# A change to a kernel

A Trainium2 kernel in raw Bass. Each change is traced through the code before it is run; then its result is given, and at the end why.

## The inputs

From the reference program:

~~~python
D_MODEL = 1024
BATCH = 1
SEQ = 512
DEPTH = 2
DEC_BATCH = 8
DEC_SEQ = 16
PAST_LEN = 256
CHUNK = 64
HEAD_DIM = 64
N_MLSTM_HEADS = 4
N_ATT_HEADS = 8
N_POOL_GROUPS = 4
POOL_GROUP_DIM = 64
POOL_WINDOWS = (2, 4, 8, 16)
POOL_HIST = 15
D_MLSTM = N_MLSTM_HEADS * HEAD_DIM
D_ATT = N_ATT_HEADS * HEAD_DIM
D_POOL = N_POOL_GROUPS * POOL_GROUP_DIM
D_MIX = D_MLSTM + D_ATT + D_POOL
N_IDX_HEADS = 4
D_IDX = 64
TOPK_MAX = 256
IDX_QBLK = 32
N_BUCKETS = 32
MAX_DISTANCE = 128
D_FF = 2816
N_EXPERTS = 8
TOP_K = 2
D_FF_EXPERT = 1408
N_DENSE = (DEPTH + 1) // 2
N_MOE = DEPTH // 2
D_IN = 4 * D_MLSTM + 2 * N_MLSTM_HEADS + 3 * D_ATT + N_IDX_HEADS * D_IDX + D_IDX + N_IDX_HEADS + D_POOL
FORGET_BIAS = 3.0
EPS = 1e-6
kernel_name = 'hybrid_streaming_mlstm_dsa_pool_step'
_drawn_inputs = setup_inputs
def setup_inputs(seed: int = 0) -> dict:
    key = jax.random.key(seed)
    keys = list(jax.random.split(key, 40))
    counter = [0]
    def nrm(shape, scale=1.0):
        k = keys[counter[0]]
        counter[0] += 1
        return jax.random.normal(k, shape, jnp.float32) * scale
    D = D_MODEL
    inputs = {
        'x_prompt': nrm((BATCH, SEQ, D)),
        'x_sample': nrm((DEC_BATCH, DEC_SEQ, D)),
        'c_prompt': nrm((BATCH, D)),
        'c_sample': nrm((DEC_BATCH, D)),
        'cache_k': nrm((DEPTH, DEC_BATCH, PAST_LEN, N_ATT_HEADS, HEAD_DIM)),
        'cache_v': nrm((DEPTH, DEC_BATCH, PAST_LEN, N_ATT_HEADS, HEAD_DIM)),
        'cache_kidx': nrm((DEPTH, DEC_BATCH, PAST_LEN, D_IDX)),
        'state_C': nrm((DEPTH, DEC_BATCH, N_MLSTM_HEADS, HEAD_DIM, HEAD_DIM), 0.5),
        'state_n': nrm((DEPTH, DEC_BATCH, N_MLSTM_HEADS, HEAD_DIM)),
        'state_m': nrm((DEPTH, DEC_BATCH, N_MLSTM_HEADS)),
        'state_pool': nrm((DEPTH, DEC_BATCH, POOL_HIST, D_POOL)),
        'rel_bias': nrm((N_BUCKETS, N_ATT_HEADS), 0.5),
        'norm_g': 1.0 + nrm((DEPTH, 2, D), 0.02),
        'w_ada': nrm((DEPTH, D, 6 * D), 0.5 * D ** -0.5),
        'b_ada': nrm((DEPTH, 6 * D), 0.02),
        'w_in': nrm((DEPTH, D, D_IN), D ** -0.5),
        'b_gates': jnp.concatenate([nrm((DEPTH, N_MLSTM_HEADS), 0.1),
                                    FORGET_BIAS + nrm((DEPTH, N_MLSTM_HEADS), 0.1)], axis=-1),
        'w_pool': nrm((DEPTH, N_POOL_GROUPS, POOL_GROUP_DIM, POOL_GROUP_DIM), POOL_GROUP_DIM ** -0.5),
        'pool_scale': 1.0 + nrm((DEPTH, D_POOL), 0.02),
        'w_out': nrm((DEPTH, D_MIX, D), D_MIX ** -0.5),
        'w1': nrm((N_DENSE, D, D_FF), D ** -0.5),
        'w3': nrm((N_DENSE, D, D_FF), D ** -0.5),
        'w2': nrm((N_DENSE, D_FF, D), D_FF ** -0.5),
        'w_router': nrm((N_MOE, D, N_EXPERTS), D ** -0.5),
        'b_router': nrm((N_MOE, N_EXPERTS), 0.01),
        'we1': nrm((N_MOE, N_EXPERTS, D, D_FF_EXPERT), D ** -0.5),
        'we3': nrm((N_MOE, N_EXPERTS, D, D_FF_EXPERT), D ** -0.5),
        'we2': nrm((N_MOE, N_EXPERTS, D_FF_EXPERT, D), D_FF_EXPERT ** -0.5),
        'final_g': 1.0 + nrm((D,), 0.02),
    }
    return inputs
def setup_inputs(seed=0):
    import zlib
    import numpy as np
    out = dict(_drawn_inputs(seed))
    spreads = {}
    factors = {'pool_scale': 4.941, 'b_router': 5.067, 'final_g': 2.933}
    for name, (base, spread) in spreads.items():
        noise = np.random.default_rng([zlib.crc32(name.encode()), seed]).standard_normal(out[name].shape)
        drawn = base * np.exp(spread * noise) if base else spread * noise
        out[name] = __import__('jax').numpy.asarray(drawn.astype(out[name].dtype))
    for name, factor in factors.items():
        out[name] = (out[name] * factor).astype(out[name].dtype)
    return out
~~~

## The kernel

This version passes the check below. Parts that the changes do not touch are left out, as marked.

~~~python
import math
from contextlib import ExitStack
import numpy as np
import concourse.bass as bass
from concourse import mybir
P = 128
D = 1024
KD = D // P
TP = 512
NB, TS = 8, 16
T = TP + NB * TS
NT = T // P
NTP = TP // P
DEPTH = 2
PAST = 256
NH, HD = 8, 64
NPAIR = NH // 2
MH = 4
# ... lines 19 to 35 left out
SCALE = HD ** -0.5
# ... lines 37 to 41 left out
NSLOT = 4
# ... lines 43 to 77 left out
def shape_constants():
# ... lines 79 to 83 left out
    c["causal"] = np.stack([caus, np.where(own, caus, NEG)], 1).astype(np.float32)
    c["batch_of"] = (p[:, None] // TS == np.arange(NB)).astype(np.float32)
# ... lines 86 to 93 left out
    half, exact = NBUK // 2, NBUK // 4
# ... lines 95 to 113 left out
    def add(self, name, n=1):
# ... lines 115 to 118 left out
        if self.i is None or name not in self.step:
# ... lines 120 to 134 left out
def z_units():
    out, b = [], 0
    for q, chunk in enumerate(Z_CHUNKS):
# ... lines 138 to 151 left out
def build(nc, a, c, o, d):
# ... lines 153 to 160 left out
    with ctx:
# ... lines 162 to 165 left out
        def along(ap, axis, n):
            u = ap.unsqueeze(axis)
            s = list(u.shape)
            s[axis] = n
            return u.broadcast_to(s)
        XT = sb("residual_t", [P, KD, T])
        MOD = sb("modulation_t", [P, DEPTH, 6 * KD, 1 + NB])
        VEC = sb("vectors_t", [P, 2 * P])
        ident = sb("ident", [P, P])
        ones = sb("ones", [P, P])
        minus_ones = sb("minus_ones", [MH, P])
        causal = sb("causal", [P, 2, P])
        batch_of = sb("batch_of", [P, NB])
# ... lines 179 to 195 left out
        scratch_memory = nc.sbuf_tensor("scratch", [P, SCRATCH], F32)
# ... lines 197 to 200 left out
        WR = ring_memory.__enter__()
# ... lines 202 to 206 left out
        def carver(t):
            at = [0]
            def carve(*shape, parts=P):
                n = int(np.prod(shape))
                v = t[0:parts, at[0]:at[0] + n]
# ... lines 212 to 225 left out
        MQ, MK = r(2, T), r(2, T)
# ... lines 227 to 229 left out
        MVA = r(NT, MH, HD + 1)
# ... lines 231 to 247 left out
        XIN, CIN, ROWS = r(NT, D), r(D, parts=1 + NB), r(2, P)
        BROW, BUK, RBT = r(NH, NREL), r(NREL, parts=NBUK), r(NH, parts=NBUK)
        M0, BG = VEC[0:MH, 144:144 + NB], VEC[0:MH, 152:154]
        g = carver(REG)
        IGP, LFP, LF0, BC, restart = (g(PADS, parts=MH) for _ in range(5))
        CH, DC, DCX = g(2, 12, parts=MH), g(12, parts=MH), g(MH, 12, parts=MH)
        RW = carver(REG)(3, T, parts=MH)
        tail = [carver(WR[:, s, KD * 256:]) for s in range(NSLOT)]
        AR, ML, MT = (tail[s](PADS, parts=MH) for s in range(3))
        TOK, DEC = tail[0](NT, 4, MH), tail[1](MH, 12)
        RLP = carver(PUP[:, :, :].rearrange("p k t -> p (k t)"))(2, TP)
# ... lines 259 to 265 stand in the diff
        CS = m(NB, MH, HD, parts=HD + 1)
# ... lines 267 to 272 stand in the diff
        BH, PT = g(4, TP), g(2, 2, 4, P)
        MXR, NMR, SUMR, PROMPT_ROWS = g(2, 2), g(2, 2), g(2, 2), g(2, 256)
        LG = [WR[:, 0:2, KD * 256:KD * 256 + TP], WR[:, 2:4, KD * 256:KD * 256 + TP],
              HTf[:, 4 * D:4 * D + 2 * TP].rearrange("p (h t) -> p h t", h=2)]
        h = carver(HTf)
        KVS = [h(2, 2, NH * HD), h(2, 2, NH * HD)]
        QB = h(NB, NPAIR, 2 * TS)
        for flat in (MQ_MK, MVA_MO):
# ... lines 281 to 290 left out
        PO, PHI, WP = h(2, T), h(2, P, parts=NB * HIST), h(2, HD)
# ... lines 292 to 301 left out
        BRB, WRT, BEFORE, PNUM, TOKF = g(NE), g(KD, 32), g(P), g(MOST_PASSES + 1, parts=1), g(NT)
# ... lines 303 to 306 left out
        CNT, NPASS, CUM, OFF, ETAB = g(NE), g(NE), g(NE), g(NE), g(MOST_PASSES + 1, NE, parts=1)
        ETABF, TRIPSF = g(MOST_PASSES + 1, parts=1), g(1, parts=1)
# ... lines 309 to 352 left out
        PS = ctx.enter_context(nc.psum_tensor("banks", [P, 8, 512], F32))
        for_act, for_dve = sem("banks_for_act"), sem("banks_for_dve")
        act_drained, dve_drained = sem("act_drained"), sem("dve_drained")
# ... lines 356 to 371 left out
        max_rows_ready, decays_log_ready, decays_ready = sem("max_rows_ready"), sem("decays_log_ready"), sem("decays_ready")
        pool_rows_ready = sem("pool_rows_ready")
        intra_ready, key_weights_ready, h_ready, state_ready = sem("intra_ready"), sem("key_weights_ready"), sem("h_ready"), sem("state_ready")
# ... lines 375 to 412 left out
        before = [1] * ADA_FIRST
# ... lines 414 to 429 left out
        tiles = lambda t: slice(t * P, (t + 1) * P)
# ... lines 431 to 453 left out
        def _(sp):
            n = Tally()
            slots = Tally()
            def chunk(parts):
# ... lines 458 to 462 left out
                for dst, src in parts(WR[:, q % NSLOT, :]):
# ... lines 464 to 466 left out
            def cols(w, spans):
                total = sum(s[1] for s in spans)
                def parts(slot):
# ... lines 470 to 699 left out
        def _(pe):
            n = Tally()
            holder = [None] * 8
            signals = {"act": (for_act, act_drained), "dve": (for_dve, dve_drained)}
# ... lines 704 to 706 left out
            def take(s, inc=1):
                wait(s, n.add(s.name, inc))
            def claim(*banks):
                for b in banks:
                    if holder[b]:
                        wait(*holder[b])
                        holder[b] = None
            def hand(ins, who, *banks):
                ready, drained = signals[who]
                ins.then_inc(ready, 1)
                done = (drained, n.add(drained.name))
                for b in banks:
                    holder[b] = done
                return done
            def mm(out, lhsT, rhs, first, last):
                return nc.tensor.matmul(out, lhsT, rhs, start=first, stop=last)
            def tr(out, in_):
                k = in_.shape[0]
                return nc.tensor.transpose(out, in_, ident[0:k, 0:k])
            def product(out, x, y, first, last):
                ins = mm(out, x[0], y[0], first, False)
                mm(out, x[0], y[1], False, False)
                return ins, mm(out, x[1], y[0], False, last)
            def fill(bank, count=1):
                for _ in range(count):
                    mm(PS[:, bank, :], FILL_X, FILL_Y, True, True)
# ... lines 733 to 747 left out
            for k in range(KD):
                b = 2 * (k % 4)
                claim(b)
                for t in range(NTP):
                    ins = tr(PS[:, b, tiles(t)], XIN[:, t, tiles(k)])
                hand(ins, "act", b)
                claim(b + 1)
                hand(tr(PS[:, b + 1, 0:P], XIN[:, NTP, tiles(k)]), "dve", b + 1)
            claim(0)
            tr(PS[:, 0, 0:P], ROWS[:, 0, :])
            k = KD + 2 * DEPTH
            hand(tr(PS[:, 0, P:P + k], ROWS[0:k, 1, :]), "dve", 0)
            claim(1)
            wait(silu_c_ready, 1)
            for k in range(KD):
                ins = tr(PS[:, 1, k * (1 + NB):(k + 1) * (1 + NB)], CIN[:, tiles(k)])
            hand(ins, "act", 1)
            for hd in range(NH):
                b = 2 + 2 * (hd % 3)
                claim(b, b + 1)
                row = RBT[:, hd:hd + 1].broadcast_to([NBUK, P])
                mm(PS[:, b, :], row, BUK[:, 0:512], True, True)
                hand(mm(PS[:, b + 1, 0:NREL - 512], row, BUK[:, 512:NREL], True, True), "act", b, b + 1)
# ... lines 771 to 774 left out
            def ada_products(bank=None):
# ... lines 776 to 780 left out
                for turn_of in range(2):
                    for g in range(4):
                        k = 2 * g + turn_of
                        ins = mm(PS[32 * g:32 * (g + 1), bank, 0:256], CT9[:, k, :], Wa[:, k, :], turn_of == 0, turn_of == 1)
# ... lines 785 to 789 left out
            def ada_turn(rows, bank=None):
# ... lines 791 to 796 left out
                for j in range(2):
                    ins = mm(PS[:, bank, j * (1 + NB):(j + 1) * (1 + NB)], rows[:, half, tiles(j)], SUM4[:, :], True, True)
# ... lines 799 to 811 left out
            ada(ADA_ROWS, ADA_FIRST)
            stage("ada")
            def norm():
                claim(5)
                for k in (0, 4):
                    take(squares_summed)
                    for t in range(NT):
                        ins = mm(PS[:, 5, t:t + 1], HT[:, k, tiles(t)], ones[:, 0:1], k == t == 0, k == 4 and t == NT - 1)
# ... lines 820 to 822 left out
                mm(PS[:, 6, :], ones[:, :], DIAG[:, 0:NTP, :].rearrange("p t j -> p (t j)"), True, True)
                hand(mm(PS[:, 7, 0:P], ones[:, :], DIAG[:, NTP, :], True, True), "dve", 6, 7)
            for l in range(DEPTH):
                norm()
                def gate_rows(banks, parts, ts):
                    claim(*banks)
                    for b, part in zip(banks, parts):
                        for t in ts:
                            ins = tr(PS[0:MH, b, tiles(t % NTP)], SM[:, t, part])
                    hand(ins, "dve", *banks)
                def gate_columns():
                    take(gates_ready)
                    claim(4)
                    for t in range(NT):
                        for i, row in enumerate((RW[:, 0, :], RW[:, 1, :], RW[:, 2, :], AR[:, 0:T])):
                            at = (t * 4 + i) * MH
                            ins = tr(PS[:, 4, at:at + MH], row[:, tiles(t)])
                    take(decay_rows_ready)
                    hand(mm(PS[:, 4, 96:96 + 12 * MH], ones[0:MH, :], DCX[:, :, :].rearrange("p h c -> p (h c)"),
                            True, True), "act", 4)
                def index_unit(t, j):
# ... lines 844 to 847 left out
                    if t < NTP:
                        w = P * (t + 1)
                        ins = mm(PS[:, b, 0:w], IQ[at, pair, tiles(t)], IK[at, 0:w], True, True)
                    else:
                        for s in range(NB):
                            ins = mm(PS[:, b, 0:KEYS_S], QM[at, pair, s, :], KIT[at, s, :], s == 0, s == NB - 1)
# ... lines 854 to 897 left out
                                                 [x[:, k, tiles(part)] for x in (ZH, ZL)], [x[:, k, cols] for x in Wf],
                                                 k == 0, k == KD - 1)
                            if k == 0:
                                free_weights(begin)
                        evicted[name] = hand(ins, who, *banks)
                for s, x in enumerate(Z_DMAS_BEFORE[l]):
                    n.count[weights_in[s].name] = 16 * (x + sum(dmas for c, dmas in enumerate(Z_DMAS) if (q + c) % NSLOT == s))
# ... lines 905 to 916 stand in the diff
                        at = slice(half * HD, (half + 1) * HD)
                        ins = mm(PS[:, 1 + half, tiles(pair)], MK[at, pair, tiles(t)], MQ[at, pair, tiles(t)], True, True)
# ... lines 919 to 924 stand in the diff
                        take(masked_q_ready)
                    else:
                        take(state_ready)
                    for hd in range(MH):
                        pair, half = divmod(hd, 2)
                        at = slice(half * HD, (half + 1) * HD)
                        out = PS[:, 4 + half, pair * (HD + 1):(pair + 1) * (HD + 1)]
                        if sample:
                            for b in range(NB):
                                ins = mm(out, MQM[at, pair, b, :], CTS[at, b, pair, :], b == 0, b == NB - 1)
# ... lines 935 to 955 stand in the diff
                        for hd in range(MH):
                            ins = mm(PS[0:HD + 1, 7, hd * HD:(hd + 1) * HD], MVA[:, t, hd, :], KW[:, hd, :], True, True)
                        hand(ins, "dve", 7)
                    claim(6)
                    take(h_ready)
                    for pair in range(2):
                        ins = tr(PS[:, 6, tiles(pair)], HTM[:, tiles(pair)])
                    hand(ins, "act", 6)
                    if t < NTP:
                        claim(7)
                        take(decays_ready)
                        for pair in range(2):
                            ins = tr(PS[:, 7, pair * (HD + 1):(pair + 1) * (HD + 1)],
                                     CPR[:, 2 * pair:2 * pair + 2, :].rearrange("p h k -> p (h k)"))
                        hand(ins, "act", 7)
                    if t == 2:
                        wait(state_in, STATE_INS * (l + 1))
                        for first in (0, 3, 6):
                            b0 = 4 + first // 3
                            claim(b0)
                            for b in range(first, min(first + 3, NB)):
                                for pair in range(2):
                                    at = ((b - first) * 2 + pair) * (HD + 1)
                                    ins = tr(PS[:, b0, at:at + HD + 1],
                                             CS[:, b, 2 * pair:2 * pair + 2, :].rearrange("p h k -> p (h k)"))
# ... lines 981 to 983 left out
                for g in range(4):
                    claim(g)
                    for j in range(4):
                        ins = tr(PS[:, g, tiles(j)], KIC[:, 4 * g + j, :, :].rearrange("p w d -> p (w d)"))
# ... lines 988 to 991 left out
                ada(ADA_ROWS, ADA_LATER[l]["index"])
# ... lines 993 to 995 left out
                for u in range(PAIR_UNITS + 3):
                    if u < PAIR_UNITS:
# ... lines 998 to 1001 left out
                        for half in range(2):
                            at = slice(half * HD, (half + 1) * HD)
                            ins = mm(PS[:, b + half, 0:w], AQ[at, pair, tiles(t)], AK[at, pair, 0:w], True, True)
# ... lines 1005 to 1011 left out
                    if 0 <= v < PAIR_UNITS:
# ... lines 1013 to 1015 left out
                        for half in range(2):
                            for j in range(t + 1):
                                ins = tr(PS[:, 4 + half, tiles(j)], LG[v % 3][:, half, tiles(j)])
# ... lines 1019 to 1021 left out
                    if v >= 0:
# ... lines 1023 to 1027 left out
                        for j in range(t + 1):
                            for half in range(2):
                                hd = 2 * pair + half
                                ins = mm(PS[half * HD:(half + 1) * HD, b, tiles(t)], AV[:, j, hd * HD:(hd + 1) * HD],
# ... lines 1032 to 1042 left out
                def turn_keys(u):
                    take(kv_in[u % KV_PLACES], 48)
                    claim(0, 1)
                    for kt in range(2):
                        for pair in range(NPAIR):
                            ins = tr(PS[:, kt, tiles(pair)], KVS[u % KV_PLACES][:, 0, kt, tiles(pair)])
# ... lines 1049 to 1051 left out
                for u in range(NB + 2):
                    v = u - 2
                    if v >= 0:
# ... lines 1055 to 1058 left out
                        for pair in range(NPAIR):
                            at = slice((v * NPAIR + pair) * TS, (v * NPAIR + pair + 1) * TS)
                            for kt in range(3):
                                for half in range(2):
                                    hd = 2 * pair + half
                                    ins = mm(PS[half * HD:(half + 1) * HD, 6, at], values[kt][:, hd * HD:(hd + 1) * HD],
                                             PTS[:, v % 2, kt, hd * TS:(hd + 1) * TS], kt == 0, kt == 2)
                        ins.then_inc(pv_done, 1)
                    if u < NB:
# ... lines 1068 to 1071 left out
                        mm(PS[:, b, 0:KEYS_S], spread[:, u, :], SELS[:, :], True, False)
                        for pair in range(NPAIR):
                            at = slice(pair * 2 * TS, (pair + 1) * 2 * TS)
                            ins = mm(PS[at, b, 0:KEYS_S], QB[:, u, pair, :], KTB[:, u % 2, pair, :], False, True)
# ... lines 1076 to 1081 left out
                    if 0 <= v < NB:
# ... lines 1083 to 1086 left out
                        for kt in range(2):
                            tr(PS[:, b, tiles(kt)], PRS[:, v % 2, tiles(kt)])
                        pts[v] = hand(tr(PS[0:TS, b, tiles(2)], PRS[:, v % 2, PAST:KEYS_S]), "act", b)
# ... lines 1090 to 1097 left out
                for k in range(2):
                    ins = tr(PS[:, 0, k * NB * HIST:(k + 1) * NB * HIST], PHI[:, k, :])
                hand(ins, "dve", 0)
                take(pooled_ready)
                for half in range(2):
                    at = slice(half * HD, (half + 1) * HD)
                    for k in range(2):
                        b = 1 + 2 * half + k
                        claim(b)
                        hand(mm(PS[at, b, :], WP[at, k, :], PO[at, k, 0:TP], True, True), "act", b)
                    claim(5 + half)
                    for k in range(2):
                        ins = mm(PS[at, 5 + half, tiles(k)], WP[at, k, :], PO[at, k, SAMPLE], True, True)
                    hand(ins, "act", 5 + half)
                stage(f"pool{l}")
                for t in range(NT):
                    claim(t % 2)
                    for pair in range(NPAIR):
                        ins = tr(PS[:, t % 2, tiles(pair)], AK[:, pair, tiles(t)])
                    hand(ins, "act", t % 2)
                claim(2)
                for t in range(NT):
                    ins = tr(PS[:, 2, t * HD:(t + 1) * HD], IK[0:HD, tiles(t)])
# ... lines 1121 to 1123 left out
                for k in range(2):
                    tr(PS[:, 3, tiles(k)], PUP[:, k, HIST + TP - P:HIST + TP])
                for k in range(2):
                    ins = tr(PS[:, 3, tiles(2 + k)], PO[:, k, SAMPLE])
# ... lines 1128 to 1315 left out
                for half in range(2):
                    wait(hidden_split, n.add("hidden_split", KD // 2))
                    with pe.Fori(0, 2) as i:
# ... lines 1319 to 1321 left out
                        for c, (f, which) in enumerate(UP_CHUNKS):
# ... lines 1323 to 1325 left out
                            for at, w in enumerate(which):
# ... lines 1327 to 1336 left out
                        for j, blocks in enumerate(W2_CHUNKS):
# ... lines 1338 to 1363 left out
        def _(act):
            n = Tally()
            def take(s, inc=1):
                act.wait_ge(s, n.add(s.name, inc))
            def func(out, in_, f, **kw):
                return nc.scalar.activation(out, in_, f, **kw)
            def copy(out, in_):
                return func(out, in_, ACT.Copy)
            def drained(ins):
                ins.then_inc(act_drained, 1)
            def link(ins):
                ins.then_inc(act_link, 1)
                take(act_link)
# ... lines 1377 to 1389 left out
            for hd in range(NH):
                b = 2 + 2 * (hd % 3)
                take(for_act)
                copy(BROW[:, hd, 0:512], PS[:, b, :])
                drained(copy(BROW[:, hd, 512:NREL], PS[:, b + 1, 0:NREL - 512]))
            also(bias_row_ready)
            stage("load")
            def ada_vectors(c, bank=None):
# ... lines 1398 to 1401 left out
                for j in range(2):
# ... lines 1403 to 1405 left out
                    ins = func(MOD[:, l, k, :], PS[:, bank, j * (1 + NB):(j + 1) * (1 + NB)], ACT.Identity,
                               bias=VEC[:, at:at + 1], scale=VEC[:, gain:gain + 1] if i % 3 == 1 else 1.0)
# ... lines 1408 to 1422 left out
            ada(ADA_ROWS, ADA_FIRST)
            stage("ada")
            def root():
# ... lines 1426 to 1428 left out
                drained(func(ROOT, PS[:, 5, 0:NT], ACT.Sqrt, scale=1.0 / D, bias=eps[:, 0:1]))
                also(root_ready)
            def modulate(k, gain, shift):
                take(scaled_ready)
                func(HT[:, k, 0:TP], NT2[:, k % 2, :], ACT.Identity, scale=gain, bias=shift).then_inc(modulated, 1)
                n.add("modulated")
            for l in range(DEPTH):
                for s, x in enumerate(Z_DMAS_BEFORE[l]):
# ... lines 1437 to 1444 left out
                def relu_unit(t, j):
# ... lines 1446 to 1451 left out
                    drained(func(out, PS[:, 4 + j, 0:w], ACT.Relu, scale=SCALE))
                    also(relu_ready)
                def beside(name, part):
                    if (name, part) == ("iq", 1):
                        take(forget_abs_ready)
                        link(func(ML[:, 0:PADS], LF0[:, :], ACT.Exp))
                        func(ML[:, 0:PADS], ML[:, 0:PADS], ACT.Ln, bias=1.0).then_inc(softplus_ready, 1)
                    if (name, part) == ("mv", 3):
                        take(exponents_ready)
                        func(DC[:, :], DC[:, :], ACT.Exp).then_inc(decays_log_ready, 1)
                        func(RW[:, :, :], RW[:, :, :], ACT.Exp).then_inc(gates_ready, 1)
                    if (name, part) == ("mo", 4):
                        take(for_act)
                        copy(TOK[:, :, :, :].rearrange("p t i h -> p (t i h)"), PS[:, 4, 0:NT * 4 * MH])
                        drained(copy(DEC[:, :, :].rearrange("p h c -> p (h c)"), PS[:, 4, 96:96 + 12 * MH]))
# ... lines 1467 to 1486 left out
                for kind, chunk, name, part, banks, who in UNITS:
# ... lines 1488 to 1495 left out
                    if kind == "f":
                        dst = {"mq": MQ[:, part, 0:HALF], "mk": MK[:, part, 0:HALF], "iq": IQ[:, part, 0:HALF],
                               "ik": IK[:, 0:HALF], "aq0": AQ[:, part, 0:HALF], "aq1": AQ[:, 2 + part % 2, 0:HALF],
                               "ak0": AK[:, part, 0:HALF], "ak1": AK[:, 2 + part % 2, 0:HALF],
                               "pu": PUP[:, part, HIST:HIST + HALF]}[name]
                        drained(copy(dst, PS[:, b, 0:HALF]))
                    elif name == "mo":
                        drained(func(MO[:, part, :], PS[:, b, 0:256], ACT.Sigmoid))
                    elif name == "mv":
                        drained(copy(MVA[:, part, :, 0:HD], PS[:, b, 0:256].rearrange("p (h d) -> p h d", h=MH)))
                    else:
# ... lines 1507 to 1517 stand in the diff
                        take(for_act)
                        drained(copy(CTP[:, :, :].rearrange("p w v -> p (w v)"), PS[:, 7, 0:2 * (HD + 1)]))
                        if t < NTP - 1:
                            also(state_ready)
                    if t == 2:
                        for first in (0, 3, 6):
                            take(for_act)
# ... lines 1525 to 1534 left out
                ada(ADA_ROWS, ADA_LATER[l]["index"])
                stage(f"index{l}")
                act.wait_ge(state_out, STATE_OUTS * (l + 1))
                for u in range(PAIR_UNITS + 3):
# ... lines 1539 to 1554 left out
                    if u < PAIR_UNITS:
                        w = P * (u % NTP + 1)
                        take(logits_ready)
                        for half in range(2):
                            logits = LG[u % 3][:, half, 0:w]
                            func(logits, logits, ACT.Exp, bias=NMR[:, u % 2, half:half + 1],
# ... lines 1561 to 1571 left out
                for u in range(NB + 1):
# ... lines 1573 to 1584 left out
                    if u < NB:
                        take(logits_ready)
                        func(PRS[:, u % 2, :], LGS[:, u % 2, :], ACT.Exp, bias=NMR2[:, u % 2:u % 2 + 1],
# ... lines 1588 to 1617 left out
                for s, x in enumerate(Z_DMAS_BEFORE[l]):
                    n.count[weights_in[s].name] = 16 * (x + sum(dmas for c, dmas in enumerate(Z_DMAS + [1] * ADA_MIX[l])
# ... lines 1620 to 1639 left out
                if l % 2:
# ... lines 1641 to 1650 left out
                    func(E2[:, :], E2[:, :], ACT.Exp).then_inc(pair_exp_ready, 1)
                    for u, unit in enumerate(EARLY_ROWS):
# ... lines 1653 to 1655 left out
                if l % 2:
# ... lines 1657 to 1672 left out
                    def up(following):
# ... lines 1674 to 1680 left out
                        for part, (first, end) in enumerate(PARTS):
# ... lines 1682 to 1702 left out
                    for u, unit in enumerate(LATE_ROWS):
# ... lines 1704 to 1782 left out
        def _(dve):
            n = Tally()
            v = nc.vector
            def take(s, inc=1):
                dve.wait_ge(s, n.add(s.name, inc))
            def link(ins):
                ins.then_inc(dve_link, 1)
                take(dve_link)
            def drained(ins, then_read=False):
                ins.then_inc(dve_drained, 1)
                k = n.add("dve_drained")
                if then_read:
                    dve.wait_ge(dve_drained, k)
# ... lines 1796 to 1802 left out
            def tt(out, x, y, op):
                return v.tensor_tensor(out, x, y, op)
            def stt(out, x, s, y, op0, op1):
                return v.scalar_tensor_tensor(out=out, in0=x, scalar=s, in1=y, op0=op0, op1=op1)
# ... lines 1807 to 1814 left out
            for k in range(KD):
                take(for_dve)
                drained(copy(XT[:, k, SAMPLE], PS[:, 2 * (k % 4) + 1, 0:P]))
            take(for_dve)
            drained(copy(VEC[:, 0:P + KD + 2 * DEPTH], PS[:, 0, 0:P + KD + 2 * DEPTH]))
            stage("load")
            for l in range(DEPTH):
                for i in range(2):
                    at = V_ADA + (l * 6 + 3 * i + 1) * KD
                    gain = V_NORM + (2 * l + i) * KD
                    ins = stt(VEC[:, at:at + KD], VEC[:, at:at + KD], 1.0, VEC[:, gain:gain + KD], ALU.add, ALU.mult)
# ... lines 1826 to 1828 left out
            def diagonal(gains):
# ... lines 1830 to 1839 left out
                tt(DIAG[:, :, :], along(ident[:, :], 1, NT), along(ROOT, 2, P), ALU.mult).then_inc(diag_ready, 1)
# ... lines 1841 to 1844 left out
            def sample_norm(shifts):
                row = along(PS[:, 7, 0:P], 1, KD)
# ... lines 1847 to 1853 left out
            def norm(gains, shifts):
                diagonal(gains)
                take(for_dve)
# ... lines 1857 to 1861 left out
            def sample_vectors(l, i):
                return along(MOD[:, l, i * KD:(i + 1) * KD, 1:], 3, TS)
            for l in range(DEPTH):
# ... lines 1865 to 1869 left out
                def gate_logs():
# ... lines 1871 to 1873 left out
                    take(for_dve)
                    v.tensor_scalar(IGP[:, 0:TP], PS[0:MH, 4, :], BG[:, 0:1], None, ALU.add)
                    drained(v.tensor_scalar(LFP[:, 0:TP], PS[0:MH, 5, :], BG[:, 1:2], None, ALU.add))
                    take(for_dve)
                    v.tensor_scalar(toks(IGP), by_batch(PS[0:MH, 6, 0:P]), BG[:, 0:1], None, ALU.add)
                    drained(v.tensor_scalar(toks(LFP), by_batch(PS[0:MH, 7, 0:P]), BG[:, 1:2], None, ALU.add), True)
                    stt(LF0[:, :], LFP[:, :], -1.0, LFP[:, :], ALU.mult, ALU.min).then_inc(forget_abs_ready, 1)
                def gate_scans():
                    take(softplus_ready)
                    link(stt(LFP[:, :], LFP[:, :], 0.0, ML[:, 0:PADS], ALU.min, ALU.subtract))
# ... lines 1884 to 1888 left out
                def gate_exponents():
# ... lines 1890 to 1898 left out
                    tt(chunks(RW[:, 0, 0:TP]), along(CH[:, 0, 0:NTP], 2, P), chunks(ML[:, 0:TP]), ALU.subtract)
                    tt(by_batch(RW[:, 0, SAMPLE]), along(CH[:, 0, NTP:], 2, TS), toks(ML), ALU.subtract)
                    v.tensor_scalar(RW[:, 1, 0:TP], MT[:, 0:TP], -1.0, None, ALU.mult)
                    v.tensor_scalar(by_batch(RW[:, 1, SAMPLE]), toks(MT), -1.0, None, ALU.mult)
                    tt(chunks(RW[:, 2, 0:TP]), chunks(AR[:, 0:TP]), along(CH[:, 1, 0:NTP], 2, P), ALU.subtract)
                    tt(by_batch(RW[:, 2, SAMPLE]), by_batch(AR[:, SAMPLE]), along(CH[:, 1, NTP:], 2, TS), ALU.subtract)\
                        .then_inc(exponents_ready, 1)
                def index_sum(t, j):
# ... lines 1907 to 1912 left out
                    else:
                        ins = stt(SC[:, 0:w], relu, weight, SC[:, 0:w], ALU.mult, ALU.add)
# ... lines 1915 to 1928 left out
                def beside(name, part):
# ... lines 1930 to 1935 left out
                    if (name, part) == ("mo", 0):
                        take(decays_log_ready)
                        tt(DCX[:, :, :], along(DC[:, :], 1, MH), delta4[:, :, 0:12], ALU.mult).then_inc(decay_rows_ready, 1)
# ... lines 1939 to 1953 left out
                def evict(kind, name, part, banks, who):
                    if who == "act":
                        return
                    take(for_dve)
                    b = banks[-1]
                    if kind == "f":
# ... lines 1960 to 1963 left out
                        dst = {"mq": MQ[:, part, HALF:], "mk": MK[:, part, HALF:], "iq": IQ[:, part, HALF:],
# ... lines 1965 to 1969 left out
                    elif name == "mv":
                        drained(copy(MVA[:, part, :, 0:HD], PS[:, b, 0:256].rearrange("p (h d) -> p h d", h=MH)))
# ... lines 1972 to 1979 left out
                take(for_dve)
# ... lines 1981 to 1990 left out
                v.memset(MVA[:, :, :, HD:HD + 1], 1.0)
# ... lines 1992 to 1999 left out
                for kind, chunk, name, part, banks, who in UNITS:
                    if chunk != seen:
                        lower(chunk + 1)
                        seen = chunk
                    evict(kind, name, part, banks, who)
                    beside(name, part)
                stage(f"z{l}")
# ... lines 2007 to 2024 stand in the diff
                        if t == 1:
                            also(masked_q_ready)
# ... lines 2027 to 2046 stand in the diff
                    link(stt(REC[:, :], NUM[:, :, HD], -1.0, NUM[:, :, HD], ALU.mult, ALU.max))
                    link(tt(REC[:, :], REC[:, :], TOK[:, t, 1, :], ALU.max))
# ... lines 2049 to 2060 stand in the diff
                    if not sample:
                        link(tt(CPR[:, :, :], CPR[:, :, :], along(DEC[0:HD + 1, :, t], 2, HD), ALU.mult))
                        take(for_dve)
                        drained(tt(CPR[:, :, :], CPR[:, :, :], PS[0:HD + 1, 7, 0:256].rearrange("p (h k) -> p h k", h=MH), ALU.add))
                        also(decays_ready)
                stage(f"mlstm{l}")
                for pair in range(2):
                    copy(blocks(QM, pair), by_batch(IQ[:, pair, SAMPLE]))
# ... lines 2069 to 2075 left out
                def logits(L, ps, bias, r, w, mask, mx, nm):
                    drained(stt(L, ps, SCALE, bias, ALU.mult, ALU.add), True)
                    if mask is not None:
                        link(tt(L, L, along(mask, 1, 2), ALU.add))
# ... lines 2080 to 2085 left out
                for u in range(PAIR_UNITS + 1):
                    if u < PAIR_UNITS:
# ... lines 2088 to 2095 left out
                        take(for_dve)
# ... lines 2097 to 2101 left out
                    if u >= 1:
# ... lines 2103 to 2107 left out
                        tt(pr, pr, along(SUMR[:, r, :], 2, w), ALU.mult).then_inc(probs_ready, 1)
# ... lines 2109 to 2116 left out
                for u in range(NB + 1):
# ... lines 2118 to 2120 left out
                    if u < NB:
                        r = u % 2
                        take(for_dve)
# ... lines 2124 to 2126 left out
                take(for_dve)
# ... lines 2128 to 2130 left out
                for sample in (False, True):
                    if sample:
# ... lines 2133 to 2140 left out
                    end = HIST + (TS if sample else TP)
                    at = lambda x, s, e: x[:, :, s:e] if sample and len(x.shape) == 3 else x[:, s:e]
# ... lines 2143 to 2156 left out
                    if not sample:
# ... lines 2158 to 2166 left out
                take(for_dve)
                drained(copy(KIO[:, :, :], PS[:, 2, 0:NT * HD].rearrange("p (t d) -> p t d", t=NT)))
                take(for_dve)
# ... lines 2170 to 2183 left out
                for m in range(KD):
                    if m in (2, 4):
                        lower(m // 2 + 1)
                    take(for_dve)
# ... lines 2188 to 2190 left out
                    stt(XT[:, m, 0:HALF], PS[:, b, 0:HALF], gate[:, 0:1], XT[:, m, 0:HALF], ALU.mult, ALU.add)
                    stt(XT[:, m, HALF:TP], PS[:, b + 1, 0:rest], gate[:, 0:1], XT[:, m, HALF:TP], ALU.mult, ALU.add)
                    drained(tt(by_batch(NTS[:, :]), by_batch(PS[:, b + 1, rest:HALF]), along(gate[:, 1:], 2, TS), ALU.mult), True)
# ... lines 2194 to 2200 left out
                if l % 2:
# ... lines 2202 to 2204 left out
                    take(for_dve)
                    drained(tt(RLG[:, :, 0:NE], PS[:, 2, 0:NT * NE].rearrange("p (t e) -> p t e", t=NT),
                               along(BRB[:, :], 1, NT), ALU.add), True)
# ... lines 2208 to 2227 left out
                    take(for_dve)
# ... lines 2229 to 2237 left out
                    link(tt(SLOT_OF[:, :, :], SLOT_OF[:, :, :], along(OFF[:, :], 1, NT), ALU.add))
# ... lines 2239 to 2242 left out
                    link(tt(ETAB[:, :, :], along(CUM[0:1, :], 1, MOST_PASSES + 1), along(PNUM[:, :], 2, NE), ALU.is_le))
# ... lines 2244 to 2251 left out
                    link(tt(REACHED[:, :, :, :], along(S12[:, :, :], 3, MAX_PASSES + 1),
                            along(along(PFIRST[:, :], 1, NT), 1, 2), ALU.is_ge))
                    tt(OF_PASS[:, :, :, :], REACHED[:, :, :, 0:MAX_PASSES], REACHED[:, :, :, 1:], ALU.subtract)
                    link(v.reduce_sum(REST[:, :, :], REACHED[:, :, :, 1:], AX))
                    link(stt(REST[:, :, :], REST[:, :, :], -float(PASS), S12[:, :, :], ALU.mult, ALU.add))
                    tt(OF_REST[:, :, :, :], along(along(SNUM[:, :], 1, NT), 1, 2), along(REST[:, :, :], 3, P), ALU.is_equal)
# ... lines 2258 to 2267 left out
                if l % 2:
# ... lines 2269 to 2317 left out
                    copy(GATES_SPREAD.rearrange("p k (b t) -> p k b t", t=TS), along(MOD[:, l, 5 * KD:6 * KD, 1:], 3, TS)).then_inc(gates_spread, 1)
# ... lines 2319 to 2435 left out
~~~

## The check

Each version is built for the chip and then run in the instruction-level simulator with its race detector on. The run must end, and the outputs must be finite and agree with the reference within bounds. A version can fail by a data race, a semaphore race, a deadlock, NaN or inf, wrong values, a read of memory that it has not written, or a refusal by the build. The simulator fills memory that was never written with NaN and refuses most reads of bytes that still belong to an earlier tile.

## Change 1, to the kernel above

~~~diff
--- before.py
+++ after.py
@@ -259,7 +259,7 @@
         SC, TOP8 = TMP[:, 2 * KD * 256:2 * KD * 256 + TP], TMP[:, 2 * KD * 256 + TP:2 * KD * 256 + TP + 8]
         g = carver(TMP)
         MQM, CPR, CTP = g(2, NB, P), g(MH, HD, parts=HD + 1), g(2, HD + 1)
-        NMX, DM = g(MH, P, parts=MH), g(MH, P)
+        NMX, DM = g(MH, P, parts=MH), [g(MH, P), tail[3](MH, P)]
         NUM, T1 = g(MH, HD + 1), g(MH, HD + 1)
         REC, HTM, KW = g(MH), g(MH * HD), g(MH, HD)
         m = carver(MIXf)
@@ -267,6 +267,8 @@
         CTS, KWM = m(NB, 2, HD + 1), m(NB, HD)
         h = carver(HTf)
         KIC, KIT, ADA_ROWS = h(NB * 2, 2, HD), h(NB, KEYS_S), h(2, 256)
+        KWM = [KWM, ADA_ROWS.rearrange("p h n -> p (h n)").rearrange("p (b k) -> p b k", k=HD)]
+        SAMPLE_BANKS = (7, 0, 1, 2)
         g = carver(TMP)
         QM, _, RL = MQM, g(2 * NB * P + 512), g(2, TP)
         g = carver(TMP)
@@ -905,12 +907,18 @@
                 release[0] = True
                 q += len(Z_CHUNKS)
                 stage(f"z{l}")
+                def max_rows():
+                    take(max_rows_ready)
+                    claim(0)
+                    hand(mm(PS[:, 0, :], minus_ones[:, :], NMX[:, :, :].rearrange("p h j -> p (h j)"), True, True), "dve", 0)
+                def turn_key_tile(t):
+                    claim(6)
+                    for pair in range(2):
+                        ins = tr(PS[:, 6, tiles(pair)], MK[:, pair, tiles(t)])
+                    hand(ins, "dve", 6)
+                max_rows()
                 for t in range(NT):
                     sample = t == NTP
-                    claim(0)
-                    take(max_rows_ready)
-                    ins = mm(PS[:, 0, :], minus_ones[:, :], NMX[:, :, :].rearrange("p h j -> p (h j)"), True, True)
-                    hand(ins, "dve", 0)
                     claim(1, 2)
                     for hd in range(MH):
                         pair, half = divmod(hd, 2)
@@ -919,6 +927,8 @@
                         if hd == 0:
                             free_weights(ins)
                     hand(ins, "dve", 1, 2)
+                    if sample:
+                        turn_key_tile(t)
                     claim(4, 5)
                     if sample:
                         wait(*states_t)
@@ -935,21 +945,20 @@
                         else:
                             ins = mm(out, MQ[at, pair, tiles(t)], CTP[at, pair, :], True, True)
                     hand(ins, "dve", 4, 5)
-                    claim(6)
-                    for pair in range(2):
-                        ins = tr(PS[:, 6, tiles(pair)], MK[:, pair, tiles(t)])
-                    hand(ins, "dve", 6)
+                    if not sample:
+                        turn_key_tile(t)
+                        max_rows()
                     claim(3)
                     take(intra_ready)
                     for hd in range(MH):
-                        ins = mm(PS[:, 3, hd * (HD + 1):(hd + 1) * (HD + 1)], DM[:, hd, :], MVA[:, t, hd, :], True, True)
+                        ins = mm(PS[:, 3, hd * (HD + 1):(hd + 1) * (HD + 1)], DM[t % 2][:, hd, :], MVA[:, t, hd, :], True, True)
                     hand(ins, "dve", 3)
                     if sample:
-                        for hd in range(MH):
-                            claim(7)
+                        for hd, b in enumerate(SAMPLE_BANKS):
+                            claim(b)
                             take(key_weights_ready)
-                            hand(mm(PS[0:HD + 1, 7, :], MVA[:, t, hd, :], KWM[:, :, :].rearrange("p b k -> p (b k)"),
-                                    True, True), "dve", 7)
+                            hand(mm(PS[0:HD + 1, b, :], MVA[:, t, hd, :], KWM[hd % 2][:, :, :].rearrange("p b k -> p (b k)"),
+                                    True, True), "dve", b)
                     else:
                         claim(7)
                         take(key_weights_ready)
@@ -1507,11 +1516,15 @@
                         at = 256 * int(name[-1])
                         drained(copy(AV[:, part, at:at + 256], PS[:, b, 0:256]))
                 stage(f"z{l}")
-                for t in range(NT):
+                def decays(t):
                     take(intra_logs_ready)
                     for hd in range(MH):
-                        ins = func(DM[:, hd, :], DM[:, hd, :], ACT.Exp, bias=TOK[:, t, 3, hd:hd + 1])
+                        ins = func(DM[t % 2][:, hd, :], DM[t % 2][:, hd, :], ACT.Exp, bias=TOK[:, t, 3, hd:hd + 1])
                     ins.then_inc(exp_ready, 1)
+                decays(0)
+                for t in range(NT):
+                    if t < NTP:
+                        decays(t + 1)
                     take(for_act)
                     drained(copy(MIX[:, 0:2, tiles(t)], PS[:, 6, 0:256].rearrange("p (k t) -> p k t", k=2)))
                     if t < NTP:
@@ -2007,18 +2020,37 @@
                 link(v.memset(CPR[:, :, :], 0.0))
                 link(v.memset(CTP[:, :, :], 0.0))
                 also(state_ready)
-                for t in range(NT):
-                    sample = t == NTP
-                    if sample:
+                def max_rows(t):
+                    if t == NTP:
                         tt(NMX[:, :, :].rearrange("p h (b t) -> p h b t", t=TS), along(toks(ML), 1, MH),
                            delta4[:, :, :].rearrange("p h (b t) -> p h b t", t=TS), ALU.mult)
                     else:
                         tt(NMX[:, :, :], along(ML[:, tiles(t)], 1, MH), delta4[:, :, :], ALU.mult)
                     also(max_rows_ready)
+                def intra_logs(t):
                     take(for_dve)
-                    drained(tt(DM[:, :, :], PS[:, 0, :].rearrange("p (h j) -> p h j", h=MH),
-                               along(causal[:, int(sample), :], 1, MH), ALU.add))
+                    drained(tt(DM[t % 2][:, :, :], PS[:, 0, :].rearrange("p (h j) -> p h j", h=MH),
+                               along(causal[:, int(t == NTP), :], 1, MH), ALU.add))
                     also(intra_logs_ready)
+                def inter(t):
+                    take(for_dve)
+                    for half in range(2):
+                        ins = tt(T1[:, half::2, :], PS[:, 4 + half, 0:2 * (HD + 1)].rearrange("p (w v) -> p w v", w=2),
+                                 along(TOK[:, t, 0, half::2], 2, HD + 1), ALU.mult)
+                    drained(ins, t == NTP)
+                def key_weights(t):
+                    take(for_dve)
+                    drained(stt(KW[:, :, :], PS[:, 6, 0:256].rearrange("p (h k) -> p h k", h=MH), SCALE,
+                                along(TOK[:, t, 2, :], 2, HD), ALU.mult, ALU.mult), True)
+                def keys_by_sample(hd):
+                    tt(KWM[hd % 2][:, :, :], along(KW[:, hd, :], 1, NB), along(batch_of[:, :], 2, HD), ALU.mult)\
+                        .then_inc(key_weights_ready, 1)
+                max_rows(0)
+                intra_logs(0)
+                for t in range(NT):
+                    sample = t == NTP
+                    if not sample:
+                        max_rows(t + 1)
                     if t < 2:
                         link(v.memset(MQM[:, t, :, :], 0.0))
                         link(copy(blocks(MQM, t), by_batch(MQ[:, t, SAMPLE])))
@@ -2027,20 +2059,23 @@
                     take(for_dve)
                     take(exp_ready)
                     for half in range(2):
-                        ins = stt(DM[:, half::2, :], PS[:, 1 + half, 0:256].rearrange("p (w j) -> p w j", w=2), SCALE,
-                                  DM[:, half::2, :], ALU.mult, ALU.mult)
+                        ins = stt(DM[t % 2][:, half::2, :], PS[:, 1 + half, 0:256].rearrange("p (w j) -> p w j", w=2), SCALE,
+                                  DM[t % 2][:, half::2, :], ALU.mult, ALU.mult)
                     drained(ins)
                     also(intra_ready)
-                    take(for_dve)
-                    for half in range(2):
-                        ins = tt(T1[:, half::2, :], PS[:, 4 + half, 0:2 * (HD + 1)].rearrange("p (w v) -> p w v", w=2),
-                                 along(TOK[:, t, 0, half::2], 2, HD + 1), ALU.mult)
-                    drained(ins)
-                    take(for_dve)
-                    drained(stt(KW[:, :, :], PS[:, 6, 0:256].rearrange("p (h k) -> p h k", h=MH), SCALE,
-                                along(TOK[:, t, 2, :], 2, HD), ALU.mult, ALU.mult), True)
-                    if not sample:
+                    if sample:
+                        key_weights(t)
+                        keys_by_sample(0)
+                        keys_by_sample(1)
+                        for hd in range(MH):
+                            ins = tt(CS[:, :, hd, :], CS[:, :, hd, :], along(DEC[0:HD + 1, hd, NTP:], 2, HD), ALU.mult)
+                        link(ins)
+                        inter(t)
+                    else:
+                        inter(t)
+                        key_weights(t)
                         also(key_weights_ready)
+                        intra_logs(t + 1)
                     take(for_dve)
                     drained(tt(NUM[:, :, :], PS[:, 3, 0:MH * (HD + 1)].rearrange("p (h v) -> p h v", h=MH), T1[:, :, :],
                                ALU.add), True)
@@ -2049,12 +2084,11 @@
                     link(v.reciprocal(REC[:, :], REC[:, :]))
                     link(tt(NUM[:, :, 0:HD], NUM[:, :, 0:HD], along(REC[:, :], 2, HD), ALU.mult))
                     if sample:
-                        for hd in range(MH):
-                            tt(KWM[:, :, :], along(KW[:, hd, :], 1, NB), along(batch_of[:, :], 2, HD), ALU.mult)\
-                                .then_inc(key_weights_ready, 1)
-                            link(tt(CS[:, :, hd, :], CS[:, :, hd, :], along(DEC[0:HD + 1, hd, NTP:], 2, HD), ALU.mult))
+                        for hd, b in enumerate(SAMPLE_BANKS):
                             take(for_dve)
-                            drained(tt(CS[:, :, hd, :], CS[:, :, hd, :], PS[0:HD + 1, 7, :].rearrange("p (b k) -> p b k", b=NB),
+                            if hd < 2:
+                                keys_by_sample(hd + 2)
+                            drained(tt(CS[:, :, hd, :], CS[:, :, hd, :], PS[0:HD + 1, b, :].rearrange("p (b k) -> p b k", b=NB),
                                        ALU.add))
                     tt(HTM[:, :].rearrange("p (h v) -> p h v", h=MH), NUM[:, :, 0:HD],
                        MO[:, t, :].rearrange("p (h v) -> p h v", h=MH), ALU.mult).then_inc(h_ready, 1)
~~~

### Trace

**1. The hunks.**
- Carving: `DM` becomes two tiles, one in TMP, one in `tail[3]` (WR slot 3, from column KD*256).
- `KWM` becomes a list; `KWM[1]` views `ADA_ROWS`. `SAMPLE_BANKS = (7, 0, 1, 2)`.
- PE: bank-0 product moved to `max_rows()`, one tile ahead; key transposes (bank 6) moved into `turn_key_tile`, before banks 4, 5 for the sample tile.
- PE: bank 3 reads `DM[t % 2]`; sample state products spread over four banks.
- ACT: `decays(t + 1)` runs one tile ahead.
- DVE: `max_rows`, `intra_logs`, `inter`, `key_weights`, `keys_by_sample` as helpers; order changed; CS decay grouped before the heads' sums.

**2. Shapes and places.** `DM[1]` is 4*128 = 512 floats. `LG` takes columns KD*256 to KD*256+TP of slots 2:4, so slot 3's tail holds at least 512. `ADA_ROWS` is 2*256 = 512 and NB*HD = 8*64 = 512, so the rearranged view is exact. In HTf it starts at 8*2*2*64 + 8*272 = 4224 (KEYS_S = PAST + TS) and ends at 4736, below KD*T = 5120. All new operands are fp32 SBUF tiles starting at partition 0, legal for DVE, ACT and PE. Nothing grows.

**3. Does PE hand DVE banks in the order in which DVE takes them?**
- PE: first 0. For t = 0..3: (1,2), (4,5), 6, 0, 3, 7. For t = 4: (1,2), 6, (4,5), 3, 7, 0, 1, 2.
- DVE: `intra_logs(0)` takes 0. For t = 0..3: the DM `stt` takes (1,2), `inter` (4,5), `key_weights` 6, `intra_logs(t + 1)` 0, NUM 3, CPR 7. For t = 4: (1,2), `key_weights` 6, `inter` (4,5), NUM 3, then 7, 0, 1, 2.

The lists agree, and each take has one `drained` in the same position. Per layer the hands are 1 + 6*4 + 8 = 33; the old loop gave 6*4 + 9 = 33. Thus the tally that `claim` waits on names the right drain.

**4. Does running ahead close a cycle?** At t = 0 DVE posts `max_rows_ready` 1, PE fills bank 0, `intra_logs(0)` runs, ACT's `decays(0)` gives `exp_ready` 1. DVE posts `max_rows(1)` before waiting for (1,2). PE fills 1, 2, 4, 5, 6, then takes `max_rows_ready` 2 and claims bank 0, drained by `intra_logs(0)`. It then waits for `intra_ready`, already on DVE's path. ACT waits in `decays(1)`; DVE reaches `intra_logs(1)` without needing ACT's bank-6 copy. After `decays(1)` ACT takes bank 6, which PE fills after `h_ready`.

At t = 2 PE's state transposes use banks 4, 5, 6, handed over in lines that are left out. ACT has done `decays(3)` and its bank copies before them, and its state loop stays under `t == 2`. At t = 3 PE claims 4, 5 and 6; nothing ACT must do there waits on t = 3. ACT then waits in `decays(4)` on `intra_logs(4)`, fed by bank 0 of PE's trip 3. At t = 4 `if t < NTP` skips the decay. No cycle.

**5. NMX with one buffer.** Can `max_rows(t + 1)` overwrite what PE reads? `intra_logs(t)` took bank 0 of tile t before, and that semaphore rides on the matmul that read NMX. For t = 3 the sample version runs after `intra_logs(3)`. Closed by `take(for_dve)`.

**6. DM with two buffers.** `intra_logs(t + 1)` writes `DM[(t + 1) % 2]`. Its last reader was PE's bank-3 product of tile t - 1; DVE took that bank before NUM in trip t - 1. ACT's exponential of t + 1 touches the other buffer than the `stt` on tile t. Its result reaches DVE through `exp_ready`, and PE through `intra_ready`. At the last tile `DM[0]` is written at t = 3, after tile 2's bank 3 was taken.

What else lives in `tail[3]`? The printed alias is `LG[1]`, written in the attention stage. DVE writes those logits after it took tile 3's bank 3, PE's last read of `DM[1]`. Layer 0's reads of LG precede layer 1's PE handoffs to DVE. Are SP's loads during this stage confined below KD*256? The chunk widths are left out. TOK and DEC sit in tails 0 and 1 throughout, and `Wa` reads KD columns of 256, but nothing printed fixes slot 3's chunk. This stays a residue, with no printed conflict.

**7. KWM[1] against ADA_ROWS and HT.** KIC ends at 2048 and KIT at 4224, so DMA fills and key-index transposes miss it. HT's contents have gone through the z products. The next printed `ada(ADA_ROWS, ...)` follows the state loop on PE. PE reads `KWM[1]` for heads 1 and 3, then makes the later ada products; the Trainium skill states that PE matmuls start and complete in program order, so the evacuation that waits on these follows the reads. DVE also took banks 0 and 2. Who writes the ada rows is left out, but its input comes from PE.

**8. Sample keys.** `key_weights(4)` drains with `then_read=True`, so KW has landed. Calls 0 and 1 raise `key_weights_ready` from 4 to 5 and 6. PE waits for 5, 6, 7, 8; one in-order engine makes all the increments. After bank 7 is taken, head 2 overwrites `KWM[0]`; after bank 0, head 3 overwrites `KWM[1]`. Each take certifies the previous matmul's read.

PE's claims: bank 7 was released by ACT's CTP copy of t = 3, bank 0 by `intra_logs(4)`, banks 1 and 2 by the DM `stt` of t = 4. `PS[0:HD + 1, b, :]` is 512 fp32, exactly a bank.

**9. Reads after writes on DVE.** The Trainium skill warns that the automatic DRAIN after every DVE op does not make a same-engine read after a write safe.
- T1 in non-sample tiles: `inter` drains without waiting, but `key_weights` then waits for a later count on `dve_drained`, which covers it. In the sample tile, with the order swapped, `drained(ins, t == NTP)` waits for `inter` itself.
- KW is covered in step 8.
- CS: four decays, `link` on the last; the sums come later. Head slices are disjoint, and the link of the last covers the earlier ones in FIFO order.
- NUM waits as before.

Could T1 or KW be overwritten early? NUM's drain is waited on before the next trip's `inter`; PE's read of KW is certified by bank 7's take.

**10. CS decayed earlier.** PE transposes CS at t = 2 after `wait(state_in, ...)`. DVE decays it after taking banks 1, 2 and 6 of t = 4, which PE filled later. The read, and the DMA's landing, are therefore ordered before the write. PE's sample product uses CTS, a separate tile. The final sums still precede `h_ready`.

**11. Moved waits.** `states_t` and `masked_q_ready` stay before the inter products on PE. `take(exp_ready)` stays beside the `stt`; `also(state_ready)` precedes all. The DM bias column `TOK[:, t + 1, 3]` was copied by ACT itself in the z units for all tiles.

**12. Forecast.** The riskiest new access is DVE's reuse of `KWM[0]` and `KWM[1]` for heads 2 and 3; `take(for_dve)` on banks 7 and 0 closes it. The next is `DM[1]` in slot 3's tail, where only unseen chunk widths leave doubt. The orders, counts and same-engine waits agree, so the version should pass.

Verdict before the run: it passes the check (chance of passing: 86 in 100).

### Result

The version passed the check. It also gave the right result on a Trainium2 chip.

## Why change 1 passed

A near version failed with a data race:

~~~text
RaceCondition: Single-core race (core 0)
READ(scratch) without proper synchronization with prior op WRITE(scratch) which is DVE instruction #321, but this READ is only synchronized with DVE instructions through #320.
Prior Instruction I-14453 : DVE TensorTensor wait:S[banks_for_dve]>=71 out=[dt.float32@scratch_set+3718:[[4684, 128], [130, 2], [1, 65]]] in=[dt.float32@banks_set+2048:[[4096, 128], [1, 130]], dt.float32@weight_ring_set+2760:[[11264, 128], [2, 2], [0, 65]]] op=AluOpType.mult 
[cut]
~~~

From that version to this one:

~~~diff
--- before.py
+++ after.py
@@ -2038,5 +2038,5 @@
                         ins = tt(T1[:, half::2, :], PS[:, 4 + half, 0:2 * (HD + 1)].rearrange("p (w v) -> p w v", w=2),
                                  along(TOK[:, t, 0, half::2], 2, HD + 1), ALU.mult)
-                    drained(ins)
+                    drained(ins, t == NTP)
                 def key_weights(t):
                     take(for_dve)
~~~

The change puts `inter(t)` after `key_weights(t)` in the sample tile. The next DVE operation is then the NUM sum, which reads T1 straight after T1 is written. In the other tiles, `key_weights` follows `inter`, and its `drained(..., True)` waits for a later count on `dve_drained`, covering T1. The old order gave the sample tile the same cover.

In the passing version `drained(ins, t == NTP)` makes DVE wait for `inter` itself in that tile. The near version had `drained(ins)`. Its message names a TensorTensor multiply from `banks_set+2048`, which is bank 4, times a `weight_ring_set` operand, into two runs of 65 in scratch. That is `inter`'s `half` 0 write of T1, DVE #321, while the reader is synchronized only through #320. The reader is cut off; it is likely the NUM sum.

The `take(for_dve)` between them waits for PE's bank 3, which does not depend on T1. The rule comes from the message, and the Trainium skill's VectorE page agrees: the automatic DRAIN after every DVE op does not make a same-engine read after a write safe. The near version on a chip: not run.

The trace in hindsight. The forecast was right. Step 9 decided it: it saw that the swapped order removes the wait of `key_weights` from behind `inter`, and named `drained(ins, t == NTP)` as the cover, which is the exact line the near version lacks. The recount gives 33 hands per layer before and after, and `ADA_ROWS` at 4224 to 4736 below 5120. Step 12 ranked the reuse of `KWM` as riskiest, though the near failure lay in T1. Step 6 left open whether slot 3's loads stay below column KD*256, because the chunk widths are left out; the pass with the race detector shows that no load conflicts with `DM[1]` in the simulator, though not where the loads end, and the chip run gave the right result. Step 7 also rested partly on left-out ada lines.

To carry over. When two VectorE steps are swapped, check whether the one moved earlier carried the completion wait that covered the other's output, and whether the next reader on that engine still has a wait on that output.
